# A change to a kernel

A Trainium2 kernel in raw Bass. Each change is traced through the code before it is run; then its result is given, and at the end why.

## The inputs

From the reference program:

~~~python
D_MODEL = 1024
BATCH = 1
SEQ = 256
DEPTH = 1
MIX_WIDTH = D_MODEL
MOBA_HEAD_DIM = 64
MOBA_WIDTH = MIX_WIDTH // 2
MOBA_HEADS = MOBA_WIDTH // MOBA_HEAD_DIM
MOBA_BLOCK = 256
MOBA_TOPK = 3
MOBA_Q_CHUNK = 64
GDN_HEAD_DIM = 128
GDN_WIDTH = MIX_WIDTH - MOBA_WIDTH
GDN_HEADS = GDN_WIDTH // GDN_HEAD_DIM
GDN_CONV = 4
GDN_CHUNK = 64
N_GROUPS = 4
EXPERTS_PER_GROUP = 8
EXPERT_TOPK = 2
EXPERT_FF = D_MODEL // 4
RMS_EPS = 1e-6
IN_SPLITS = (MOBA_WIDTH, MOBA_WIDTH, MOBA_WIDTH, 3 * GDN_WIDTH, GDN_WIDTH, GDN_HEADS, GDN_HEADS)
IN_PROJ_WIDTH = 3 * MOBA_WIDTH + 4 * GDN_WIDTH + 2 * GDN_HEADS
GRID_W = 64
CTX_LEN = 256
HEAD_DIM = 64
A_HEADS = 8
A_KV_HEADS = 2
A_WINDOW = 128
A_BLOCK = 128
B_HEADS = 8
NA_MAX_KH = 8
NA_KW = 16
NA_ROW_BLOCK = 2
A_WIDTH = A_HEADS * HEAD_DIM
A_KV_WIDTH = A_KV_HEADS * HEAD_DIM
B_WIDTH = B_HEADS * HEAD_DIM
MIX_WIDTH_2 = A_WIDTH + B_WIDTH
IN_COLS = A_WIDTH + 2 * A_KV_WIDTH + 3 * B_WIDTH
N_MOD = 6
ROPE_BASE = 10000.0
EPS = 1e-6
def setup_inputs(seed=0):
    out = dict(first_inputs(seed))
    for name, value in second_inputs(seed + 1).items():
        if name != "x":
            out[name + "_2"] = value
    return out
def setup_inputs(seed=0):
    import zlib
    import numpy as np
    out = dict(_drawn_inputs(seed))
    spreads = {}
    factors = {'gdn_norm': 3.549,
     'final_norm': 2.919,
     'b_mod_2': 3.455,
     'norm1_g_2': 6.725,
     'qn_a_2': 8.0,
     'kn_a_2': 8.0,
     'sink_a_2': 8.0,
     'qn_b_2': 8.0,
     'kn_b_2': 8.0,
     'rpb_b_2': 25.646,
     'on_a_2': 13.955,
     'on_b_2': 19.901,
     'norm2_g_2': 3.933}
    for name, (base, spread) in spreads.items():
        noise = np.random.default_rng([zlib.crc32(name.encode()), seed]).standard_normal(out[name].shape)
        drawn = base * np.exp(spread * noise) if base else spread * noise
        out[name] = __import__('jax').numpy.asarray(drawn.astype(out[name].dtype))
    for name, factor in factors.items():
        out[name] = (out[name] * factor).astype(out[name].dtype)
    return out
~~~

## The kernel

This version passes the check below. Parts that the changes do not touch are left out, as marked.

~~~python
from contextlib import ExitStack
import concourse.bass as bass
import numpy as np
from concourse import mybir
F32 = mybir.dt.float32
F32R = mybir.dt.float32r
I32 = mybir.dt.int32
ALU = mybir.AluOpType
ACT = mybir.ActivationFunctionType
AX = mybir.AxisListType.X
P = 128
T = 256
# ... lines 13 to 17 left out
HB = 64
BIG = 1e30
MH, MD = 8, 64
GH, GD = 4, 128
# ... lines 22 to 24 left out
NG, EG, NE, FF = 4, 8, 32, 256
NR = NG + NE
SLOTS = 32
EPG = P // SLOTS
ROUNDS = T // SLOTS
PASSES = NE // EPG
GRID = 64
AH, BH, HD = 8, 8, 64
# ... lines 33 to 46 left out
def constants():
    cols, at = [], {}
    def put(name, a):
        full = np.zeros((P, a.shape[1]), np.float32)
        full[:a.shape[0]] = a
        at[name] = (sum(c.shape[1] for c in cols), a.shape[1])
        cols.append(full)
    i = np.arange(P)
    put("ident", np.eye(P))
    put("neghalf", np.full((P, 16), -0.5))
    put("ident_blocks", np.tile(np.eye(HB), (2, 1)))
    put("upto", (i[:, None] <= i[None, :]).astype(np.float64))
    put("before", (i[:, None] < i[None, :]).astype(np.float64))
    put("ones", np.ones((P, P)))
    put("future", np.where(i[None, :] < i[:, None], BIG, 0.0))
    key = np.arange(T)
    put("causal", np.concatenate([np.where(i[None, :] > i[:, None], -BIG, 0.0),
                                  np.where(key[None, :] > P + i[:, None], -BIG, 0.0)], 1))
    half = np.arange(HB)
    for n in range(LEVELS - 1):
        b = 1 << n
        block = ((half[:, None] // (2 * b) == half[None, :] // (2 * b)) & (half[:, None] // b % 2 == 0)
                 & (half[None, :] // b % 2 == 1))
        put(f"level{n}", np.tile(block.astype(np.float64), (2, 1)))
    put("slots", np.tile(np.tile(np.arange(SLOTS), EPG)[None], (P, 1)))
    put("sum2", np.stack([(i % 32 == 0), (i % 32 == 1)], 1).astype(np.float64))
    put("sumrow", np.tile((i % 32 == 0)[:, None], (1, P)).astype(np.float64))
    q = np.arange(T)
# ... lines 75 to 81 stand in the diff
    ok = ok.reshape(T // GRID, GRID, T)[:, ::-1].reshape(T, T)
    flip = np.kron(np.eye(P // GRID), np.eye(GRID)[::-1])
    put("flip", flip)
    put("columns", np.where(ok, 0.0, -BIG).reshape(NB, P, T).transpose(1, 0, 2).reshape(P, NB * T))
    inv = (1.0 / (np.float32(10000.0) ** (np.arange(16, dtype=np.float32) / np.float32(16)))).astype(np.float32)
    ang = lambda pos: pos.astype(np.float32)[:, None] * inv[None]
    r, c = ang(q // GRID), ang(q % GRID)
    cos = np.concatenate([np.cos(r), np.cos(r), np.cos(c), np.cos(c)], 1)
    sin = np.concatenate([-np.sin(r), np.sin(r), -np.sin(c), np.sin(c)], 1)
    put("cos", cos.reshape(NB, P, HD).transpose(1, 0, 2).reshape(P, NB * HD))
    put("sin", sin.reshape(NB, P, HD).transpose(1, 0, 2).reshape(P, NB * HD))
    put("tie", np.tile(np.concatenate([np.arange(NG, 0, -1), np.arange(EG, 0, -1)])[None], (P, 1)))
    put("epsq", np.full((P, 1), GD * EPS))
    put("epsk", np.full((P, 1), EPS))
    return np.ascontiguousarray(np.concatenate(cols, 1).astype(np.float32)), at
ROWS = {}
# ... lines 98 to 103 left out
def two_blocks(nc, consts, where, i, out):
    with ExitStack() as ctx:
        def sb(name, shape, dt=F32):
            return ctx.enter_context(nc.sbuf_tensor(name, shape, dt))
        def sem(name):
            return ctx.enter_context(nc.semaphore(name))
        C = sb("consts", [P, consts.shape[1]])
        def c(name):
            a, n = where[name]
            return C[:, a:a + n]
# ... lines 114 to 118 left out
        for group in ((("hidden_parts", 2048, [P, 2, 2, 512]), ("unit_parts0", 8192, [P, 2, SLOT]),
# ... lines 120 to 127 left out
            with ExitStack() as place:
                for name, first, shape in group:
                    if first > end:
                        place.enter_context(nc.sbuf_tensor(f"before_{name}", [P, first - end], F32))
# ... lines 132 to 145 left out
        sink = sb("sinks", [P, AH])
        brow = sb("bmod_rows", [6 * KD, P])
        bcol = sb("bmod_cols", [P, 6 * KD])
        col = sb("small", [P, 512])
        csil = sb("silu_cols", [P, KD, 32])
        xjunk = sb("square_junk", [P, 2, 512])
        def ar(a, *dims):
            n = int(np.prod(dims))
            v = arena[:, a:a + n]
            if len(dims) == 1:
                return v
            names = "abcd"[:len(dims)]
            return v.rearrange(f"p ({' '.join(names)}) -> p {' '.join(names)}", **dict(zip(names[1:], dims[1:])))
# ... lines 159 to 191 left out
        first_places = {5: (ar(14848, 2, 512), ar(15872, 2, 512)), 6: (ar(20004, 2, 512), ar(21028, 2, 512)),
                        7: (ar(13312, 2, 512), ar(25636, 2, 512))}
        hTx = ar(0, KD, T)
        E2, PT2 = ar(24740, 4, 512), ar(22052, 4, 512)
        sqo, sqs = ar(4096, 2, 4, P), ar(5120, 4, P)
        oT, h3T = ar(2048, KD, T), ar(0, KD, T)
        hnx = ar(4096, NB, D)
# ... lines 199 to 206 stand in the diff
        fhid, fsg = ar(6144, 2, 512), ar(7168, 2, 512)
        tabs = ar(13824, 4, NB, HD)
        grows = ar(17444, NB, 512)
        PSV = [ctx.enter_context(nc.psum_tensor(f"psv{n}", [P, 512], F32)) for n in range(3)]
        PSA = [ctx.enter_context(nc.psum_tensor(f"psa{n}", [P, 512], F32)) for n in range(3)]
        PSX = [ctx.enter_context(nc.psum_tensor(f"psx{n}", [P, 512], F32)) for n in range(2)]
        rpb_pad = nc.dram_tensor("rpb_pad", (BH, 1024), F32, kind="Internal").ap()
        out_sum_ready, out_sum_added = sem("out_sum_ready"), sem("out_sum_added")
        tokens_gained = sem("tokens_gained")
        route_gained, logits_ready = map(sem, ("route_gained", "logits_ready"))
        halves_scaled, parts_squared = sem("halves_scaled"), sem("parts_squared")
        s_ident, s_const, s_gain, s_gate, s_rows, s_small, s_wr = map(sem, ("s_ident", "s_const", "s_gain", "s_gate", "s_rows", "s_small", "s_wr"))
        s_x = [sem(f"s_x{b}") for b in range(NB)]
        s_ctx, s_fin_bc, s_ffn_bc, s_out = map(sem, ("s_ctx", "s_fin_bc", "s_ffn_bc", "s_out"))
        s_pad0, s_pad1, s_pad2, s_bias_rows, bias_done = map(sem, ("s_pad0", "s_pad1", "s_pad2", "s_bias_rows", "bias_done"))
        v_ready, v_free, a_ready, a_free = map(sem, ("v_ready", "v_free", "a_ready", "a_free"))
        mod_ready, mod_copied = sem("mod_ready"), sem("mod_copied")
        power_req, power_done, dve_chain, act_chain = map(sem, ("power_req", "power_done", "dve_chain", "act_chain"))
        moe_unit_used, moe_onehots_picked = sem("moe_unit_used"), sem("moe_onehots_picked")
        ctx_landed, ctx_ready, ctx_copied = map(sem, ("ctx_landed", "ctx_ready", "ctx_copied"))
        ctx_a_landed, ctx_a_ready, ctx_a_copied = map(sem, ("ctx_a_landed", "ctx_a_ready", "ctx_a_copied"))
        unit_landed = [sem(f"unit_landed{n}") for n in range(NS)]
        expert_landed = [sem(f"expert_landed{n}") for n in range(MU)]
        first_landed = {n: sem(f"first_landed{n}") for n in first_places}
        squares_done, rows_normed, pad_done, silu_done, conv_done, qk_squares_done, qk_normed = map(
            sem, ("squares_done", "rows_normed", "pad_done", "silu_done", "conv_done", "qk_squares_done", "qk_normed"))
        log_decay_done, decay_rows_done, decay_exp_done, decay_arg_done, decay_done, csil_ready, csil_done, softplus_req, softplus_done = map(
            sem, ("log_decay_done", "decay_rows_done", "decay_exp_done", "decay_arg_done", "decay_done", "csil_ready", "csil_done", "softplus_req",
                  "softplus_done"))
        corner_zeroed, s_swapped = sem("corner_zeroed"), sem("s_swapped")
        level_masked, moba_values_done, moba_values_copied = map(sem, ("level_masked", "moba_values_done", "moba_values_copied"))
        moba_max_done, moba_exp_done, moba_probs_done, delta_out_done, first_block_done = map(
            sem, ("moba_max_done", "moba_exp_done", "moba_probs_done", "delta_out_done", "first_block_done"))
        route_exp_req, route_exp_done, chosen_done, trips_ready = map(
            sem, ("route_exp_req", "route_exp_done", "chosen_done", "trips_ready"))
        moe_onehots_done, moe_tokens_ready, moe_tokens_copied, moe_scatter_ready, moe_scatter_copied, moe_gate_up_done, moe_silu_done, moe_hidden_done, moe_hidden_turned, moe_hidden_copied, moe_down_done, moe_down_copied, moe_sums_ready, moe_sums_added = map(
            sem, ("moe_onehots_done", "moe_tokens_ready", "moe_tokens_copied", "moe_scatter_ready", "moe_scatter_copied", "moe_gate_up_done", "moe_silu_done", "moe_hidden_done", "moe_hidden_turned", "moe_hidden_copied", "moe_down_done",
                  "moe_down_copied", "moe_sums_ready", "moe_sums_added"))
        scores2_done, exps2_done, turned2_done, probs2_copied, heads_squared = map(sem, ("scores2_done", "exps2_done", "turned2_done", "probs2_copied", "heads_squared"))
        upper_done, lower_done, columns_split = map(sem, ("upper_done", "lower_done", "columns_split"))
        gates_projected, gates_copied = sem("gates_projected"), sem("gates_copied")
        in1_upper_done, in1_lower_done = sem("in1_upper_done"), sem("in1_lower_done")
        in2_upper_done, in2_lower_done, in2_unit_used, tokens_upper_done, tokens_split = map(
            sem, ("in2_upper_done", "in2_lower_done", "in2_unit_used", "tokens_upper_done", "tokens_split"))
# ... lines 251 to 258 stand in the diff
            sem, ("mlp_bank_ready", "mlp_down_done", "mlp_gate_done", "mlp_hidden_done", "mlp_sum_done", "result_done"))
        ss = col[:, 0:2]
        rstd = col[:, 4:6]
        both_ss, both_rstd = col[:, 0:4], col[:, 4:8]
        gab = col[:, 8:24].rearrange("p (b n) -> p b n", b=NB)
        beta = col[:, 24:32].rearrange("p (b n) -> p b n", b=NB)
        gl = col[:, 32:40].rearrange("p (b n) -> p b n", b=NB)
        Gc = col[:, 40:48].rearrange("p (b n) -> p b n", b=NB)
        gam = col[:, 48:56].rearrange("p (b n) -> p b n", b=NB)
        bgam = col[:, 56:60]
        nbeta = col[:, 60:68].rearrange("p (b n) -> p b n", b=NB)
        kd_arg, kd = col[:, 68:72], col[:, 72:76]
        gt = col[:, 76:100].rearrange("p (n b k) -> p n b k", n=3, b=NB)
        alog = col[:, 100:104]
        mmax = col[:, 104:108]
        msum = col[:, 108:112]
        minv = col[:, 112:116]
        ssg = col[:, 116:124]
        rsg = col[:, 132:140]
        nm2 = col[:, 144:176]
        rs2 = col[:, 176:208]
        den = col[:, 208:240]
# ... lines 281 to 286 stand in the diff
        gates_row = ar(25264, T)
        part_ss = col[:, 456:464]
        trips_i = sb("trips", [P, 2], I32)
        def slot_of(n):
            return ring[:, n % NS, :]
        pre = []
        def unit512(lst, w, c0, ncols=512):
            kk = SLOT // ncols
            for k0 in range(0, KD, kk):
                lst.append((ncols, w[k0 * P:(k0 + kk) * P, c0:c0 + ncols].rearrange("(k p) n -> p k n", p=P)))
# ... lines 297 to 301 left out
        pre.append((8, w_in[:, 3584:3592].rearrange("(k p) n -> p k n", p=P)))
# ... lines 303 to 323 left out
        mod_bank = PSX[1]
# ... lines 325 to 362 left out
        for n in range(FP):
            unit512(post, wg2, n * 256, 256)
            unit512(post, wu2, n * 256, 256)
            post.append((D, wd2[n * 256:(n + 1) * 256, :].rearrange("(k p) n -> p k n", p=P)))
# ... lines 367 to 371 left out
        NORM_AT = {"kca": (16, 2), "kcb": (0, 8), "ka": (20, 2), "qa": (24, 8), "kb": (40, 8), "qb": (0, 8)}
        NORMED = {"kca": 1, "kcb": 2, "ka": 3, "qa": 4, "kb": 5, "qb": 6}
        SQUARED = {"kca": 1, "kcb": 2, "ka": 3, "qa": 4, "kb": 6, "qb": 8}
        def norm_cols(name):
            first, nh = NORM_AT[name]
            return first, 2 * nh
# ... lines 378 to 382 left out
        def in2_view(v):
            return v.rearrange("p (k n) -> p k n", k=4)
        tiles2 = [(b, kind, h) for b in range(NB) for kind in range(2)
                  for h in (PAIRS_A if kind == 0 else range(8))]
        TB = (PSV[0], PSV[1])
        NT = len(tiles2)
# ... lines 389 to 394 stand in the diff
        def mlp_used(q):
            kind, n = mlp[q]
            return (mlp_down_done, n + 1) if kind == 2 else (mlp_bank_ready, 4 * n + 2 + 2 * kind)
        def mlp_behind(n):
            return [q for q in range(3 * n + 2 if n else 3, 3 * n + 5) if q < len(mlp)]
        block = ctx.enter_context(nc.Block())
        at = {}
        freed, freed2 = [], []
        @block.tensor
        def _(pe):
            def split_product(o, l, r, first, last):
                pe.matmul(o, l[0], r[0], start=first, stop=False)
# ... lines 407 to 421 left out
            def unit(k=1):
                nonlocal nu
                got = []
                for _ in range(k):
                    pe.wait_ge(unit_landed[nu % NS], 16 * (nu // NS + 1))
                    ncols, src = pre[nu]
                    got.append(slot_view(nu, ncols, src))
                    nu += 1
                return got
            ident = c("ident")
# ... lines 432 to 437 left out
            def turn(src):
# ... lines 439 to 457 left out
            pe.transpose(bank[:, 0:KD], rows[0:KD, :], ident[0:KD, 0:KD]).then_inc(v_ready, 1)
# ... lines 459 to 531 left out
            pe.transpose(bank[:, N_ROWS:N_ROWS + 6 * KD], brow[:],
                         ident[0:6 * KD, 0:6 * KD]).then_inc(v_ready, 1)
# ... lines 534 to 648 left out
            def moba_turn(h):
# ... lines 650 to 653 left out
                pe.transpose(bank[:, 2 * P:3 * P], mE[:, h % 2, 2 * P:3 * P], ident).then_inc(v_ready, 1)
# ... lines 655 to 917 left out
            def project_rows(n):
                nonlocal nu2
                banks = []
                for r in range(2):
# ... lines 922 to 939 left out
                    freed2.append(in2_used(u_))
            nt = 0
            def turn_heads(name, src_of, heads):
                nonlocal nt
                pe.wait_ge(qk2_normed, NORMED[name])
                for cp in range(0, len(heads), 2):
# ... lines 946 to 948 left out
                    for m, cc in enumerate(heads[cp:cp + 2]):
                        for b in range(NB):
                            mm = pe.transpose(PSV[nt % 3][:, m * T + b * P:m * T + b * P + P], src_of(b, cc), ident)
# ... lines 952 to 954 left out
            turn_heads("kca", lambda b, cc: cA[:, b, 0:128], [0])
            project_rows(3)
            turn_heads("ka", lambda b, cc: pA[:, b, 512:640], [0])
            turn_heads("kcb", lambda b, cc: cB[:, b, cc * P:(cc + 1) * P], [0, 1, 2, 3])
# ... lines 959 to 963 left out
            turn_heads("qa", lambda b, cc: pA[:, b, cc * P:(cc + 1) * P], [0, 1, 2, 3])
            queries_at = nt
            turn_heads("kb", lambda b, cc: pB[:, b, 512 + cc * P:512 + (cc + 1) * P], [0, 1, 2, 3])
            keys_at = nt
            SB = at["SB"] = (PSA[na % 3], PSA[(na + 2) % 3], PSA[(na + 1) % 3], PSV[2])
            def scores2(p):
                steps = []
                for n in (2 * p, 2 * p + 1):
                    if n >= 4:
                        pe.wait_ge(exps2_done, n - 3)
                    b, kind, h = tiles2[n]
                    if kind == 1 and h == 0:
# ... lines 976 to 1020 stand in the diff
                        vs += [cA[:, m, 128 + HD * (h // 4):128 + HD * (h // 4) + HD] for m in range(2)]
                    else:
                        vs = [pB[:, m, 1024 + h * HD:1024 + (h + 1) * HD] for m in range(2)]
                        vs += [cB[:, m, 512 + h * HD:512 + (h + 1) * HD] for m in range(2)]
                    steps.append([(PSX[n // 8 % 2][r0:r0 + HD, c0:c0 + P], vs[m], PT2[:, n % 4, m * P:(m + 1) * P])
                                  for m in range(4)])
                for m, two in enumerate(zip(*steps)):
                    for o_, l_, r_ in two:
                        mm = pe.matmul(o_, l_, r_, start=(m == 0), stop=(m == 3))
                        if m == 3:
                            mm.then_inc(values2_done, 1)
            out_units = [unit2(nu2 + m) for m in range(4)]
            nu2 += 4
            halves = {(0, 0): (SB[0], SB[1]), (0, 1): (PSV[(nv + 2) % 3], PSV[nv % 3]),
                      (1, 0): (PSV[(nv + 1) % 3], SB[2]), (1, 1): (PSX[0], PSX[1])}
            at["halves"] = halves
            def project_out(b, half, kinds=(0, 1)):
                for kind in kinds:
                    for k in range(4 * kind, 4 * kind + 4):
                        mm = pe.matmul(halves[b, half][kind][:], oT[:, k, b * P:(b + 1) * P],
# ... lines 1041 to 1045 left out
            turn_heads("qb", lambda b, cc: pB[:, b, cc * P:(cc + 1) * P], [0, 1, 2, 3])
            pe.wait_ge(mod_copied, MOD_LAST + 1)
            pe.matmul(PSX[1][:], c("sumrow"), t1, start=True, stop=True).then_inc(last_gate_summed, 1)
            pe.wait_ge(heads_copied, keys_at)
            for p in range(NT // 2 + 2):
                if 0 < p < NT // 2:
                    scores2(p)
                if p == 1:
                    pe.wait_ge(heads_copied, nt)
                if p >= 2:
                    if p == NT // 2 + 1:
                        project_out(0, 0, (1,))
                    values2(p - 2)
# ... lines 1059 to 1074 stand in the diff
            project_out(1, 0)
            freed2.extend([(halves_ready, 6)] * 2)
            pe.wait_ge(rows_normed, 6)
            turn_block(hnx, 0)
            h0_at = nv
            at["h", 0] = na
            pe.wait_ge(power_req, HEAD_POWERS[1])
# ... lines 1082 to 1088 left out
            acc = (PSX[0], PSX[1], fv[0], fa[0])
# ... lines 1090 to 1148 left out
        def _(sp):
# ... lines 1150 to 1158 left out
            for name, src in (("attn", v("attn_norm").rearrange("l (c p) -> (l c) p", p=P)),
# ... lines 1160 to 1169 left out
                r0 = ROWS[name]
                if src.shape[1] == HD:
                    sp.dma_start(rows[r0:r0 + 1, :].rearrange("a (t d) -> a t d", t=2),
                                 src.unsqueeze(1).broadcast_to((1, 2, HD))).then_inc(s_rows, 16)
                    continue
                sp.dma_start(rows[r0:r0 + src.shape[0], :], src).then_inc(s_gain if name == "attn" else s_rows, 16)
# ... lines 1176 to 1181 left out
            sp.dma_start(head4[:, 0, :], v("A_log").broadcast_to((P, 4))).then_inc(s_small, 16)
            sp.dma_start(head4[:, 1, :], v("dt_bias").broadcast_to((P, 4))).then_inc(s_small, 16)
            for n, name in enumerate(("qn_a_2", "kn_a_2", "qn_b_2", "kn_b_2")):
                sp.dma_start(qkn[:, n, :], v(name).broadcast_to((P, HD))).then_inc(s_small, 16)
            sp.dma_start(sink[:], v("sink_a_2").broadcast_to((P, AH))).then_inc(s_small, 16)
            for which in range(2):
                c0 = (2 + 3 * which) * D
                sp.dma_start(gbc[:, which, :], v("b_mod_2")[:, c0:c0 + D].broadcast_to((P, D))).then_inc(s_gate, 16)
# ... lines 1190 to 1279 left out
        def _(act):
            na = 0
            nch = 0
            def link(ins):
                nonlocal nch
                nch += 1
                ins.then_inc(act_chain, 1)
                act.wait_ge(act_chain, nch)
# ... lines 1288 to 1297 left out
            def turned(dst, scale=None, shift=None, pairs=(1, 3)):
                for kp in pairs:
                    bank = a_take()
                    for kk in range(2):
# ... lines 1302 to 1307 left out
                        else:
                            ins = act.activation(dst[:, k, :], b_, ACT.Identity, scale=scale[:, k:k + 1],
                                                 bias=shift[:, k:k + 1])
# ... lines 1311 to 1318 left out
            act.activation(row_parts[:, 0], hT, ACT.Copy).then_inc(in1_upper_done, 1)
            def upper1(j):
# ... lines 1321 to 1324 left out
                act.activation(in1_upper[IN1_UPPER[j]][:], slot_of(n), ACT.Copy).then_inc(in1_upper_done, 1)
            def conv_inputs(n):
                bank = a_take()
                act.activation(convin[:, 2 * n:2 * n + 2, 3:], bank[:].rearrange("p (c t) -> p c t", c=2),
                               ACT.Copy).then_inc(a_free, 1)
# ... lines 1330 to 1335 left out
            def moba_inputs(n):
                bank = a_take()
                act.activation(qk[:, 2 * n:2 * n + 2, :], bank[:].rearrange("p (c t) -> p c t", c=2),
                               ACT.Copy).then_inc(a_free, 1)
# ... lines 1340 to 1347 left out
            act.activation(gate_parts[:, 0].rearrange("p k c -> p (k c)"), slot_of(6)[:, 0:KD * 8],
                           ACT.Copy).then_inc(in1_upper_done, 1)
# ... lines 1350 to 1365 left out
            act.activation(gates_row[0:8, :], PSX[0][0:8, 0:T], ACT.Copy).then_inc(gates_copied, 1)
            act.wait_ge(s_const, 16)
            for n in range(4):
                bank = a_take()
                act.activation(sq[:, 2 * n:2 * n + 2, :], bank[:].rearrange("p (c t) -> p c t", c=2), ACT.Sqrt,
                               scale=(float(GD) if n < 2 else 1.0),
                               bias=(c("epsq") if n < 2 else c("epsk"))).then_inc(a_free, 1)
# ... lines 1373 to 1376 left out
            act.activation(alog[:], head4[:, 0, :], ACT.Exp).then_inc(softplus_done, 1)
# ... lines 1378 to 1386 left out
            def x_mod(n):
# ... lines 1388 to 1390 left out
                act.activation(mod_part(n), mod_bank[:], ACT.Copy).then_inc(mod_copied, 1)
            act.wait_ge(log_decay_done, 2)
            for j in range(2):
                act.dma_start(nbeta_swapped[HB * j:HB * j + HB], col[HB - HB * j:P - HB * j, 60:68]).then_inc(s_swapped, 16)
            act.activation(gam[:], Gc[:], ACT.Exp).then_inc(decay_exp_done, 1)
            act.wait_ge(decay_arg_done, 1)
            act.activation(kd[:], kd_arg[:], ACT.Exp).then_inc(decay_exp_done, 1)
            moba_inputs(3)
            act.activation(DU[:], DU[:], ACT.Exp).then_inc(decay_done, 1)
# ... lines 1400 to 1402 left out
            def level_xy(n):
# ... lines 1404 to 1407 left out
                if n == LEVELS - 1:
                    bank = a_take()
                    act.activation(Y[0:HB].rearrange("p b h j -> p (b h) j")[:, :, HB:P], blocks(bank, NB * GH)[0:HB],
                                   ACT.Copy).then_inc(a_free, 1)
                    return
                for odd in range(2 if n > 0 else 0):
                    bank = a_take()
                    act.activation(every_second(Xc, odd), blocks(bank, 4), ACT.Copy).then_inc(a_free, 1)
                if 0 < n < LEVELS - 2:
                    bank = a_take()
                    act.activation(Yc[:], blocks(bank, NB * GH), ACT.Copy).then_inc(a_free, 1)
                    return
                for odd in range(2):
                    bank = a_take()
                    if n == 0:
                        act.activation(every_second(Yc, odd), blocks(bank, 4), ACT.Copy).then_inc(a_free, 1)
# ... lines 1424 to 1429 left out
            def moba_exp(h):
# ... lines 1431 to 1433 left out
                for b in range(NB):
                    s0, n = b * P, (b + 1) * P
                    ins = act.activation(mE[:, h % 2, s0:s0 + n], mS[:, h % 2, s0:s0 + n], ACT.Exp,
                                         bias=mmax[:, 2 * (h % 2) + b:2 * (h % 2) + b + 1],
                                         accum_out=msum[:, 2 * (h % 2) + b:2 * (h % 2) + b + 1])
                ins.then_inc(moba_exp_done, 1)
            def x_moba(pair):
                act.wait_ge(moba_values_done, 2 * pair + 2)
                act.activation(mixT[:, pair, :], PSX[0][:, 0:T], ACT.Copy).then_inc(moba_values_copied, 1)
# ... lines 1443 to 1454 left out
            act.dma_start(ffn_bc, v("ffn_norm").broadcast_to((P, D))).then_inc(s_ffn_bc, 16)
# ... lines 1456 to 1464 left out
            act.dma_start(fin_bc, v("final_norm").unsqueeze(0).broadcast_to((P, D))).then_inc(s_fin_bc, 16)
# ... lines 1466 to 1474 left out
            def a_out(dsts):
                for dst in dsts:
                    bank = a_take()
                    act.activation(dst, bank[:, 0:dst.shape[1]], ACT.Copy).then_inc(a_free, 1)
            act.wait_ge(s_pad2, 16)
            act.wait_ge(route_exp_req, 1)
            act.activation(rt[:, 136:146], rt[:, 136:146], ACT.Exp).then_inc(route_exp_done, 1)
            mXT, mCT, mG, mHT, mY = PSA[0:2], PSV[0], PSV[1], PSV[2], (PSA[2], PSX[0])
            def context_out(b):
                act.wait_ge(ctx_a_ready, b + 1)
                act.activation(cA[:, b, :], mY[b][:, 0:256], ACT.Copy).then_inc(ctx_a_copied, 1)
            def expert_pass(t, first=False, context=None):
                if not first:
                    act.wait_ge(moe_gate_up_done, t)
                for half in range(2):
                    act.wait_ge(moe_tokens_ready, 2 * t + 1 + half)
                    act.activation(XT[:, 4 * half:4 * half + 4, :], mXT[half][:].rearrange("p (k s) -> p k s", k=4),
                                   ACT.Copy).then_inc(moe_tokens_copied, 1)
                def weights_out():
                    act.wait_ge(moe_scatter_ready, t + 1)
                    act.activation(CT[:], mCT[:, 0:NB * P], ACT.Copy).then_inc(moe_scatter_copied, 1)
# ... lines 1496 to 1505 left out
                def rows_out(half):
                    act.wait_ge(moe_down_done, 2 * t + 1 + half)
                    act.activation(Ysb[:, half, :], mY[half][:], ACT.Copy).then_inc(moe_down_copied, 1)
# ... lines 1509 to 1542 left out
            def upper2(n):
# ... lines 1544 to 1548 left out
                act.activation(in2_place(n)[:], slot_of(NPRE + n), ACT.Copy).then_inc(in2_upper_done, 1)
            def rows_out(n, dsts, squared=None):
                for b, dst in enumerate(dsts):
                    bank = a_take()
                    src = bank[:, 0:dst.shape[1]] if len(dst.shape) == 2 else bank[:].rearrange("p (v c d) -> p v c d", c=4, v=2)
                    act.activation(dst, src, ACT.Copy).then_inc(a_free, 1)
# ... lines 1555 to 1560 left out
            def heads_out(dst, scale=None):
                nonlocal nt
                chunks = dst.shape[1]
                for cp in range(0, chunks, 2):
# ... lines 1565 to 1570 left out
                    else:
                        ins = act.activation(dst[:, cp:cp + w_, :], bank, ACT.Copy, scale=scale)
# ... lines 1573 to 1577 left out
            for b in range(NB):
# ... lines 1579 to 1581 left out
                act.activation(token_parts[:, 0, b], hTx[:, :, b * P:(b + 1) * P], ACT.Copy).then_inc(tokens_upper_done, 1)
# ... lines 1583 to 1589 left out
            for b in range(NB):
                bank = a_take()
                act.activation(pA[:, b, 512:768], bank[:, 0:256], ACT.Copy).then_inc(a_free, 1)
# ... lines 1593 to 1601 left out
            heads_out(kcaT, gain_col("kna"))
            upper2(8)
            rows_out(3, [pB[:, b, 0:512] for b in range(NB)], ("qb", [pB[:, b, 0:512] for b in range(NB)]))
            heads_out(kaT)
            heads_out(kcbT, gain_col("knb"))
            act.wait_ge(qk2_normed, NORMED["qa"])
            x_mod(MOD_LAST)
            act.wait_ge(first_block_done, NB)
# ... lines 1610 to 1647 stand in the diff
                act.wait_ge(unit_landed[(NPRE + u_) % NS], 16 * ((NPRE + u_) // NS + 1))
                if q >= 3:
                    act.wait_ge(*mlp_used(q - 3))
                act.activation(unit_parts[q % 3][:, 0, :], slot_of(NPRE + u_), ACT.Copy).then_inc(upper_done, 1)
            act.wait_ge(values2_done, NT)
            for q in range(3):
                upper(q)
# ... lines 1655 to 1669 left out
        def _(dve):
            nv = nch = nrs = nsq = 0
            vec = nc.vector
            def link(ins):
                nonlocal nch
                nch += 1
                ins.then_inc(dve_chain, 1)
                dve.wait_ge(dve_chain, nch)
# ... lines 1678 to 1682 left out
            def rsqrt(src, dst, n, scale=None):
# ... lines 1684 to 1838 left out
            def level_w(n):
                outs = [v_take()[:, 0:4 * HB].rearrange("p (k j) -> p k j", k=4) for _ in range(2)]
                scale = nbeta.rearrange("p b n -> p (b n)")
# ... lines 1842 to 2017 left out
            vec.tensor_tensor(sel[:], g4, s8.unsqueeze(2).broadcast_to((P, NB, NG, EG)), ALU.mult).then_inc(chosen_done, 1)
# ... lines 2019 to 2041 left out
            dve.sem_inc(v_free, 2)
# ... lines 2043 to 2133 left out
            def head_sums(name, srcs):
                nonlocal nrs
                first, nh = NORM_AT[name]
                for b, src in enumerate(srcs):
                    dve.wait_ge(rows2_squared, SQUARED[name] + b)
                    n = 2 * nh // len(srcs)
                    vec.tensor_reduce(ssn[:, first + b * n:first + (b + 1) * n], src, AX, ALU.add).then_inc(rows2_summed, 1)
                dve.wait_ge(rows2_summed, SQUARED[name] + len(srcs) - 1)
                a_, n = norm_cols(name)
                vec.tensor_scalar(rsn[:, a_:a_ + n], ssn[:, a_:a_ + n], 1.0 / HD, EPS, ALU.mult, ALU.add).then_inc(power_req, 1)
# ... lines 2144 to 2147 left out
            def head_scale(name, views, gain=None):
                first, nh = NORM_AT[name]
# ... lines 2150 to 2166 left out
                ins.then_inc(qk2_normed, 1)
# ... lines 2168 to 2181 left out
            head_sums("ka", [sq_rows.rearrange("p b (h d) -> p b h d", d=HD)[:, :, 0:2, :]])
# ... lines 2183 to 2186 left out
            for n in range(2):
                gain, by = qkn[:, n, :], (0.125, 1.0)[n]
                vec.scalar_tensor_tensor(tabs[:, 2 * n], c("cos").rearrange("p (b d) -> p b d", b=NB), by,
                                         gain.unsqueeze(1).broadcast_to((P, NB, HD)), ALU.mult, ALU.mult)
                for w_ in range(2):
                    def part(v_, w__):
                        return v_.rearrange("p (u w s) -> p u w s", u=2, w=2)[:, :, w__, :]
                    for b in range(NB):
                        ins = vec.scalar_tensor_tensor(part(tabs[:, 2 * n + 1, b, :], w_),
                                                       part(c("sin")[:, b * HD:(b + 1) * HD], w_), by,
# ... lines 2197 to 2205 left out
            dve.wait_ge(qk2_normed, NORMED["ka"])
# ... lines 2207 to 2210 left out
            head_sums("qb", [by_heads(sq_rows[:, b, :], 8) for b in range(NB)])
            def mask_bias(b):
                mask = c("columns")[:, b * T:(b + 1) * T].unsqueeze(1).broadcast_to((P, BH, T))
                dve.wait_ge(s_bias_rows, 64 * (b + 1))
                vec.tensor_tensor(bias[b], bias[b], mask, ALU.add).then_inc(bias_done, 1)
            head_scale("qb", [pB[:, b, 0:512] for b in range(NB)])
            def last_gate():
# ... lines 2218 to 2241 stand in the diff
                nrs += 1
                assert nrs == HEAD_POWERS[b]
                vec.tensor_scalar(rs5[:, 2 * b:2 * b + 2], PSX[0][:, 4 * b:4 * b + 4].rearrange("p (k c) -> p k c", c=2)[:, :, 0],
                                  1.0 / 512, EPS, ALU.mult, ALU.add).then_inc(power_req, 1)
            def lower(q):
                dve.wait_ge(upper_done, q + 1)
# ... lines 2248 to 2276 stand in the diff
                xv = xres[:, b, half * 512:half * 512 + 512]
                gate = gbc[:, 0, half * 512:half * 512 + 512]
                for kind in range(2):
                    m = 4 * b + 2 * half + kind
                    dve.wait_ge(halves_ready, m + 1)
                    if m % 4 == 0:
# ... lines 2283 to 2350 left out
        def _(pool):
# ... lines 2352 to 2383 left out
            for name in ("kca", "kcb", "ka", "qa", "kb", "qb"):
                first, n = norm_cols(name)
# ... lines 2386 to 2408 left out
~~~

## The check

Each version is built for the chip and then run in the instruction-level simulator with its race detector on. The run must end, and the outputs must be finite and agree with the reference within bounds. A version can fail by a data race, a semaphore race, a deadlock, NaN or inf, wrong values, a read of memory that it has not written, or a refusal by the build. The simulator fills memory that was never written with NaN and refuses most reads of bytes that still belong to an earlier tile. The race detector takes semaphore waits and drains, with what follows from them, as order. Queue order serves between TensorE's matmuls and transposes, except in the row-tile case below; on another engine it does not order a compute instruction's write after an earlier compute instruction's read, whatever the distance. It also counts as data races, when nothing orders them, two engines on one PSUM bank and 32-partition quadrant, reads included; two matmuls from different row tiles of one tiling mode into one bank and quadrant; and two Pool instructions in which different Q7 cores both read or both write the same 16 partitions, the cores being counted from each operand's start partition. A wait on an engine's compute instruction covers its earlier compute instructions. Most reads of SBUF or PSUM bytes last written under another tensor's name are refused, padding included.

## Change 1, to the kernel above

~~~diff
--- before.py
+++ after.py
@@ -75,7 +75,6 @@
     near = np.where(np.abs(key[None] - q[:, None]) <= 128, 0.0, -BIG)
     edge = np.concatenate([near[0:P, P:T], near[P:T, 0:P]], 1)
     put("window", edge)
-    put("window_swapped", np.roll(edge, GRID, 0))
     qc, kc = q % GRID, key % GRID
     cs = np.clip(qc - 8, 0, GRID - 16)
     ok = (kc[None] >= cs[:, None]) & (kc[None] < cs[:, None] + 16)
@@ -199,8 +198,9 @@
         xgain = ar(24736, NB, D)
         pA = ar(8192, NB, 768)
         pB = ar(9728, NB, 1536)
-        qaT, kaT, qbT, kbT = ar(15360, 4, T), ar(16384, 1, T), ar(16640, 4, T), ar(17664, 4, T)
-        kcaT, kcbT = ar(18688, 1, T), ar(18944, 4, T)
+        keys_a, qaT, keys_b, qbT = ar(15360, 1, 2 * T), ar(15872, 4, T), ar(16896, 4, 2 * T), ar(18944, 4, T)
+        kaT, kcaT, kbT, kcbT = keys_a[:, :, 0:T], keys_a[:, :, T:2 * T], keys_b[:, :, 0:T], keys_b[:, :, T:2 * T]
+        o_scaled, share_cols, share_rows = ar(5632, 512), ar(12800, AH, HD), ar(13312, 512)
         bias = (ar(6144, BH, T), ar(0, BH, T))
         sq_kca, sq_kcb, sq_rows = ar(16384, NB, 128), ar(15360, NB, 512), ar(14336, NB, 512)
         t0, t1 = ar(12800, 512), ar(13312, 512)
@@ -251,8 +251,10 @@
         last_gate_summed, last_gate_added = sem("last_gate_summed"), sem("last_gate_added")
         rows2_squared, rows2_summed, heads_turned, heads_copied = map(
             sem, ("rows2_squared", "rows2_summed", "heads_turned", "heads_copied"))
-        qk2_normed, max2_done, sink_exp_done, probs2_normed, values2_done, values2_copied = map(
-            sem, ("qk2_normed", "max2_done", "sink_exp_done", "probs2_normed", "values2_done", "values2_copied"))
+        qk2_normed, max2_done, sink_exp_done, values2_done, values2_copied = map(
+            sem, ("qk2_normed", "max2_done", "sink_exp_done", "values2_done", "values2_copied"))
+        sinks_shifted, shares_ready, heads_scaled, heads_summed = map(
+            sem, ("sinks_shifted", "shares_ready", "heads_scaled", "heads_summed"))
         sums2_ready, halves_ready, halves_added = map(sem, ("sums2_ready", "halves_ready", "halves_added"))
         mlp_gate_summed, mlp_up_summed = sem("mlp_gate_summed"), sem("mlp_up_summed")
         mlp_bank_ready, mlp_down_done, mlp_gate_done, mlp_hidden_done, mlp_sum_done, result_done = map(
@@ -281,6 +283,8 @@
         ssn = col[:, 240:304]
         rsn = col[:, 368:432]
         mxt = col[:, 432:434]
+        nsink = col[:, 474:482]
+        warm = col[:, 482:483]
         ss5, rs5 = col[:, 440:444], col[:, 448:452]
         nbeta_swapped = col[:, 464:472]
         qnb_col = col[:, 472:473]
@@ -389,6 +393,13 @@
         def stat(n):
             b, kind, h = tiles2[n]
             return kind * 16 + b * 8 + h
+        def stats_of(k):
+            first = stat(8 * k) - tiles2[8 * k][2]
+            return slice(first, first + 8)
+        def turn_at(n):
+            return n + max(0, n - 2) // 8
+        def shares_at(k):
+            return min(8 * k + 10, NT) + k
         mlp = [(0, 0), (1, 0)]
         for n in range(FP):
             mlp += [(m, n + 1) for m in range(2) if n + 1 < FP] + [(2, n)]
@@ -976,45 +987,46 @@
                         pe.wait_ge(bias_done, b + 1)
                     bank = SB[n % 4]
                     if kind == 0:
-                        r0, ch, kch, qT, kT, kcT = HD * (h // 4), h % 4, 0, qaT, kaT, kcaT
-                        plain, masked = (0, P) if b == 0 else (P, 0)
+                        r0 = HD * (h // 4)
+                        st = [(bank[:], qaT[r0:r0 + HD, h % 4, b * P:(b + 1) * P], keys_a[r0:r0 + HD, 0, :], True, True)]
                     else:
-                        r0, ch, kch, qT, kT, kcT = HD * (h % 2), h // 2, h // 2, qbT, kbT, kcbT
-                    q = qT[r0:r0 + HD, ch, b * P:(b + 1) * P]
-                    keys, ckeys = kT[r0:r0 + HD, kch, :], kcT[r0:r0 + HD, kch, :]
-                    if kind == 0:
-                        st = [(bank[:, plain:plain + P], q, keys[:, plain:plain + P], True, True),
-                              (bank[:, masked:masked + P], q, keys[:, masked:masked + P], True, False)]
-                        mask, turn, k0, kn = (c("window_swapped") if n % 2 else c("window"))[:, b * P:(b + 1) * P], ident, masked, P
-                    else:
-                        st = [(bank[:, 0:T], q, keys, True, False)]
-                        mask, turn, k0, kn = bias[b][:, h, :], c("flip"), 0, T
-                    for m in range(2):
-                        i0, o0 = GRID * (m ^ n % 2), GRID * m
-                        st.append((bank[o0:o0 + GRID, k0:k0 + kn], turn[i0:i0 + GRID, i0:i0 + GRID], mask[i0:i0 + GRID],
-                                   False, True))
-                    steps.append(st + [(bank[:, T:2 * T], q, ckeys, True, True)])
+                        r0 = HD * (h % 2)
+                        st = [(bank[:], qbT[r0:r0 + HD, h // 2, b * P:(b + 1) * P], keys_b[r0:r0 + HD, h // 2, :], True, False)]
+                        for m in range(2):
+                            i0, o0 = GRID * (m ^ n % 2), GRID * m
+                            st.append((bank[o0:o0 + GRID, 0:T], c("flip")[i0:i0 + GRID, i0:i0 + GRID],
+                                       bias[b][i0:i0 + GRID, h, :], False, True))
+                    steps.append(st)
                 for two in zip(*steps):
                     for o_, l_, r_, first, last in two:
                         mm = pe.matmul(o_, l_, r_, start=first, stop=last)
                         if two[0] is steps[0][-1]:
                             mm.then_inc(scores2_done, 1)
             def turn2(n):
-                pe.wait_ge(probs2_normed, n + 1)
-                if n >= 2:
-                    pe.wait_ge(probs2_copied, n - 1)
+                pe.wait_ge(exps2_done, n + 1)
+                t = turn_at(n)
+                if t >= 2:
+                    pe.wait_ge(probs2_copied, t - 1)
                 for m in range(4):
-                    mm = pe.transpose(TB[n % 2][:, m * P:(m + 1) * P], E2[:, n % 4, m * P:(m + 1) * P], ident)
+                    mm = pe.transpose(TB[t % 2][:, m * P:(m + 1) * P], E2[:, n % 4, m * P:(m + 1) * P], ident)
+                mm.then_inc(turned2_done, 1)
+            def shares_by_query(k):
+                pe.wait_ge(shares_ready, k + 1)
+                t = shares_at(k)
+                pe.wait_ge(probs2_copied, t - 1)
+                for cc in range(4):
+                    mm = pe.matmul(TB[t % 2][:, cc * P:(cc + 1) * P], share_cols[:, 2 * cc:2 * cc + 2, :], ident,
+                                   start=True, stop=True)
                 mm.then_inc(turned2_done, 1)
             def values2(p):
                 steps = []
                 for n in (2 * p, 2 * p + 1):
-                    pe.wait_ge(probs2_copied, n + 1)
+                    pe.wait_ge(probs2_copied, turn_at(n) + 1)
                     b, kind, h = tiles2[n]
                     if n == 8:
                         pe.wait_ge(last_gate_added, 1)
                     if n % 8 == 0 and n >= 16:
-                        pe.wait_ge(values2_copied, n // 8 - 1)
+                        pe.wait_ge(heads_scaled, n // 8 - 1)
                     r0, c0 = HD * (h % 2), P * (h // 2)
                     if kind == 0:
                         vs = [pA[:, m, 640 + HD * (h // 4):640 + HD * (h // 4) + HD] for m in range(2)]
@@ -1059,16 +1071,19 @@
                 if 1 <= p <= NT // 2:
                     turn2(2 * p - 2)
                     turn2(2 * p - 1)
+                if p % 4 == 1 and p > 4:
+                    shares_by_query(p // 4 - 1)
                 if p == NT // 2 - 1:
                     pe.wait_ge(values2_copied, 2)
                     pe.wait_ge(exps2_done, NT - 2)
                     project_out(0, 0, (0,))
             def square_sums(k):
-                pe.wait_ge(values2_copied, k + 1)
+                pe.wait_ge(heads_summed, k + 1)
                 pe.matmul(PSX[0][:, 2 * k:2 * k + 2], sqs[:, k, :], c("ones")[:, 0:2],
                           start=True, stop=True).then_inc(sums2_ready, 1)
             for k in range(3):
                 square_sums(k)
+            pe.wait_ge(probs2_copied, shares_at(3) + 1)
             project_out(0, 1)
             pe.wait_ge(power_req, HEAD_POWERS[0])
             square_sums(3)
@@ -1610,38 +1625,47 @@
             rows_out(4, [pB[:, b, 1024:1536] for b in range(NB)])
             heads_out(qaT)
             heads_out(kbT, gain_col("knb"))
+            act.activation(warm, sink[:, 0:1], ACT.Exp, scale=0.0)
             heads_out(qbT, qnb_col)
             def head_squares(k):
-                act.wait_ge(values2_done, 8 * (k + 1))
+                act.wait_ge(heads_scaled, k + 1)
                 if k >= 2:
-                    act.wait_ge(values2_copied, k - 1)
-                act.activation(sqo[:, k % 2, :, :], PSX[k % 2][:].rearrange("p (c t) -> p c t", c=4),
+                    act.wait_ge(heads_summed, k - 1)
+                act.activation(sqo[:, k % 2, :, :], o_scaled.rearrange("p (c t) -> p c t", c=4),
                                ACT.Square).then_inc(heads_squared, 1)
             def exps2(n):
                 SB = at["SB"]
                 act.wait_ge(max2_done, n + 1)
-                b, kind, h = tiles2[n]
-                if kind == 0:
-                    act.activation(den[:, stat(n):stat(n) + 1], sink[:, h:h + 1], ACT.Exp,
-                                   bias=nm2[:, stat(n):stat(n) + 1]).then_inc(sink_exp_done, 1)
                 if n >= 4:
-                    act.wait_ge(turned2_done, n - 3)
+                    act.wait_ge(turned2_done, turn_at(n - 4) + 1)
                 act.activation(E2[:, n % 4, :], SB[n % 4][:], ACT.Exp, bias=nm2[:, stat(n):stat(n) + 1],
                                accum_out=rs2[:, stat(n):stat(n) + 1]).then_inc(exps2_done, 1)
-            def probs2(m):
-                act.wait_ge(turned2_done, m + 1)
-                if m >= 4:
-                    act.wait_ge(values2_done, m - 3)
-                act.activation(PT2[:, m % 4, :], TB[m % 2][:], ACT.Copy).then_inc(probs2_copied, 1)
-            for p in range(NT // 2 + 3):
+            def sink_exps(k):
+                act.wait_ge(sinks_shifted, k // 2 + 1)
+                act.activation(den[:, stats_of(k)], den[:, stats_of(k)], ACT.Exp).then_inc(sink_exp_done, 1)
+            def probs2(n):
+                act.wait_ge(turned2_done, turn_at(n) + 1)
+                if n >= 4:
+                    act.wait_ge(values2_done, n - 3)
+                act.activation(PT2[:, n % 4, :], TB[turn_at(n) % 2][:], ACT.Copy).then_inc(probs2_copied, 1)
+            def shares_out(k):
+                act.wait_ge(turned2_done, shares_at(k) + 1)
+                if k >= 1:
+                    act.wait_ge(heads_scaled, k)
+                act.activation(share_rows, TB[shares_at(k) % 2][:], ACT.Copy).then_inc(probs2_copied, 1)
+            for p in range(NT // 2 + 4):
                 if p < NT // 2:
                     exps2(2 * p)
                     exps2(2 * p + 1)
-                if p % 4 == 2 and p > 4:
+                if p % 8 == 3 and p < NT // 2:
+                    sink_exps(p // 4)
+                if p % 4 == 3 and p > 4:
                     head_squares(p // 4 - 1)
                 if 1 <= p <= NT // 2:
                     probs2(2 * p - 2)
                     probs2(2 * p - 1)
+                if p % 4 == 1 and p > 4:
+                    shares_out(p // 4 - 1)
             def upper(q):
                 kind, n = mlp[q]
                 u_ = at["mlp"] + 3 * n + kind
@@ -2218,24 +2242,33 @@
                 dve.wait_ge(last_gate_summed, 1)
                 gv = gbc[:, 1, 512:1024]
                 vec.tensor_tensor(gv, gv, PSX[1][:], ALU.add).then_inc(last_gate_added, 1)
-            def norm_probs(n):
-                b, kind, h = tiles2[n]
-                j = stat(n)
-                dve.wait_ge(exps2_done, n + 1)
-                total = rs2[:, j:j + 1]
-                if kind == 0:
-                    link(vec.tensor_tensor(total, total, den[:, j:j + 1], ALU.add))
+            def shift_sinks(k):
+                vec.tensor_tensor(den[:, stats_of(k)], sink[:], nm2[:, stats_of(k)], ALU.add).then_inc(sinks_shifted, 1)
+            def shares(k):
+                dve.wait_ge(exps2_done, 8 * k + 8)
+                total = rs2[:, stats_of(k)]
+                if k % 2 == 0:
+                    dve.wait_ge(sink_exp_done, k // 2 + 1)
+                    link(vec.tensor_tensor(total, total, den[:, stats_of(k)], ALU.add))
                 link(vec.reciprocal(total, total))
-                vec.tensor_scalar(E2[:, n % 4, :], E2[:, n % 4, :], total, None, ALU.mult).then_inc(probs2_normed, 1)
+                if k >= 1:
+                    dve.wait_ge(turned2_done, shares_at(k - 1) + 1)
+                vec.tensor_copy(share_cols, total.unsqueeze(2).broadcast_to((P, AH, HD))).then_inc(shares_ready, 1)
             def outputs(k):
                 b, kind = divmod(k, 2)
-                dve.wait_ge(heads_squared, k + 1)
-                vec.tensor_reduce(sqs[:, k, :], sqo[:, k % 2, :, :].rearrange("p c t -> p t c"), AX, ALU.add)
+                dve.wait_ge(values2_done, 8 * k + 8)
+                dve.wait_ge(probs2_copied, shares_at(k) + 1)
+                link(vec.tensor_tensor(o_scaled, PSX[k % 2][:], share_rows, ALU.mult))
+                dve.sem_inc(heads_scaled, 1)
                 for cc in range(4):
                     row = ROWS["on_a"] + 4 * kind + cc
-                    ins = vec.tensor_scalar(oT[:, 4 * kind + cc, b * P:(b + 1) * P], PSX[k % 2][:, cc * P:(cc + 1) * P],
+                    ins = vec.tensor_scalar(oT[:, 4 * kind + cc, b * P:(b + 1) * P], o_scaled[:, cc * P:(cc + 1) * P],
                                             vc[:, row:row + 1], None, ALU.mult)
                 ins.then_inc(values2_copied, 1)
+            def head_sums2(k):
+                dve.wait_ge(heads_squared, k + 1)
+                vec.tensor_reduce(sqs[:, k, :], sqo[:, k % 2, :, :].rearrange("p c t -> p t c"), AX,
+                                  ALU.add).then_inc(heads_summed, 1)
             def head_norm(b):
                 nonlocal nrs
                 dve.wait_ge(sums2_ready, 3 + b)
@@ -2248,29 +2281,39 @@
                 kind, n = mlp[q]
                 hi, lo = (unit_parts[q % 3][:, m, :] for m in range(2))
                 vec.tensor_tensor(lo, slot_of(NPRE + at["mlp"] + 3 * n + kind), hi, ALU.subtract).then_inc(lower_done, 1)
-            def max2(n):
-                b, kind, h = tiles2[n]
-                j = stat(n)
-                dve.wait_ge(scores2_done, n + 1)
-                src = at["SB"][n % 4][:]
+            def max2(p):
+                for n in (2 * p, 2 * p + 1):
+                    b, kind, h = tiles2[n]
+                    dve.wait_ge(scores2_done, n + 1)
+                    bank = at["SB"][n % 4]
+                    if kind == 0:
+                        far = bank[:, (1 - b) * P:(2 - b) * P]
+                        link(vec.tensor_tensor(far, far, c("window")[:, b * P:(b + 1) * P], ALU.add))
+                        ins = vec.tensor_reduce(mxt[:, n % 2:n % 2 + 1], bank[:], AX, ALU.max, negate=True)
+                    else:
+                        j = stat(n)
+                        vec.tensor_reduce(nm2[:, j:j + 1], bank[:], AX, ALU.max, negate=True).then_inc(max2_done, 1)
                 if kind == 0:
-                    link(vec.tensor_reduce(mxt[:, n % 2:n % 2 + 1], src, AX, ALU.max))
-                    vec.tensor_scalar(nm2[:, j:j + 1], mxt[:, n % 2:n % 2 + 1], sink[:, h:h + 1], -1.0,
-                                      ALU.max, ALU.mult).then_inc(max2_done, 1)
-                else:
-                    vec.tensor_reduce(nm2[:, j:j + 1], src, AX, ALU.max, negate=True).then_inc(max2_done, 1)
-            for p in range(NT // 2 + 3):
+                    link(ins)
+                    j, h0 = stat(2 * p), tiles2[2 * p][2]
+                    vec.tensor_tensor(nm2[:, j:j + h - h0 + 1:h - h0], mxt, nsink[:, h0:h + 1:h - h0],
+                                      ALU.min).then_inc(max2_done, 2)
+            vec.tensor_scalar(nsink, sink[:], -1.0, None, ALU.mult)
+            for p in range(NT // 2 + 4):
                 if p < NT // 2:
-                    max2(2 * p)
-                    max2(2 * p + 1)
+                    max2(p)
+                    if p % 8 == 3:
+                        shift_sinks(p // 4)
                     if p in (1, 8):
                         mask_bias(p // 8)
                     if p == 2:
                         last_gate()
-                    norm_probs(2 * p)
-                    norm_probs(2 * p + 1)
+                if p % 4 == 0 and p > 0 and p <= NT // 2:
+                    shares(p // 4 - 1)
                 if p % 4 == 2 and p > 4:
                     outputs(p // 4 - 1)
+                if p % 4 == 3 and p > 4:
+                    head_sums2(p // 4 - 1)
             head_norm(0)
             lower(0)
             def add_attention(b, half):
~~~

### Trace

1. Hunks in order.
- Constants: `window_swapped` is dropped.
- Arena: keys and context keys are paired in `keys_a` and `keys_b`; `o_scaled`, `share_cols` and `share_rows` are new.
- Semaphores: `probs2_normed` goes; `sinks_shifted`, `shares_ready`, `heads_scaled`, `heads_summed` come.
- `col`: `nsink` 474:482 and `warm` 482:483.
- Helpers: `stats_of`, `turn_at`, `shares_at`.
- PE: one score matmul over 512 columns, no window matmuls, an extra turn per eight tiles.
- ACT: `warm`, `head_squares` from `o_scaled`, batched `sink_exps`, `shares_out`.
- DVE: `shift_sinks`, `shares`, new `outputs`, `head_sums2`, paired `max2`.

2. Arena places. `keys_a` is 15360..15872, `qaT` ..16896, `keys_b` ..18944, `qbT` ..19968. `o_scaled` is 5632..6144, between `sqs` (ends 5632) and `bias[0]` (starts 6144). `share_cols` is 12800..13312 and `share_rows` 13312..13824, exactly `t0` and `t1`, and `tabs` starts at 13824. Does `kcaT`, now at 15616..15872, hit `sq_kcb` (15360..16384) while DVE still sums it? `turn_heads("kca")` waits only for `NORMED["kca"]` = 1. Whether `head_sums("kcb")` precedes that increment is in the omitted lines, so it stays undecided. The same holds for users of 17152..18944 when `kcbT` is written.

3. `t1` is read by the `sumrow` matmul before PE's main loop, while `shares_out(0)` first writes `share_rows` after `turned2_done` reaches 11, a later PE instruction. That is ordered by `act.wait_ge(turned2_done, shares_at(k) + 1)`.

4. Scores. `keys_a[r0:r0 + HD, 0, :]` is 512 wide, one full bank, with plain keys in 0:256 and context keys in 256:512, as the old two matmuls laid them. For kind 1 the flip matmuls add over columns 0:T with start False, after a start over the whole bank. The other half is complete from the first matmul. For kind 0 DVE adds the window to `far = bank[:, (1 - b) * P:(2 - b) * P]`: block 0 masks 128:256 and block 1 masks 0:128, matching the old `masked` values. One PSUM input and fp32 output are legal.

5. Turn numbers. `turn_at(0..9)` = 0..9 and `shares_at(0)` = 10; `turn_at(10)` = 11. Middle: `turn_at(17)` = 18, `shares_at(1)` = 19, `turn_at(18)` = 20. Last: `turn_at(31)` = 34 and `shares_at(3)` = min(34, 32) + 3 = 35. PE issues the shares at p = 5, 9, 13, 17 after `turn2(2p-1)`, and ACT copies them at the same p. The counts agree.

6. Is there a cycle of waits? `shares(0)` at DVE p=4 needs `exps2_done` 8, from ACT p=3. It also needs `sink_exp_done` 1, from ACT p=3, which needs `sinks_shifted` 1 from DVE p=3. PE p=5 needs `shares_ready` 1, given. `outputs(0)` at DVE p=6 needs `values2_done` 8 (PE p=5) and `probs2_copied` 11 (ACT p=5). ACT p=7 squares after `heads_scaled` 1, and `head_sums2(0)` follows at DVE p=7. `values2` at n=16 (p=10) wants `heads_scaled` 1. The tail has `outputs(3)` at p=18 and `head_squares(3)` and `head_sums2(3)` at p=19, inside range(20). No cycle appears.

7. `o_scaled` reuse. `outputs(1)` at p=10 overwrites what `head_squares(0)` read; `head_sums2(0)` at p=7 waited for `heads_squared` 1. DVE's own earlier reads precede several `link` waits. The read after the write inside `outputs` is held by `link(...)`.

8. `nsink` is written with no link, but the first `max2(0)` link on the window add covers it before the `ALU.min` reads it. `mxt` is covered by `link(ins)` on the second reduce. Slices: assuming pairs h0 and h0+4 (the `PAIRS_A` definition is left out, the row tiles by `h // 4` suggest it), `j:j+5:4` has two columns. The min of negated values is the negated max, as before. `max2_done` rises by 2 once per kind 0 pair, so the tile counts agree.

9. `shift_sinks(k)` reads `nm2[:, stats_of(k)]`. Who holds it behind the last writer? Trip p=3: `max2(3)` handles tiles 6 and 7, kind 0, b 0. It ends with `link(ins)` and then `vec.tensor_tensor(nm2[:, j:...], mxt, nsink..., ALU.min).then_inc(max2_done, 2)`. That last write has no link. The next DVE instruction, since `p % 8 == 3`, is `vec.tensor_tensor(den[:, stats_of(k)], sink[:], nm2[:, stats_of(k)], ALU.add)`. It reads nm2 columns 0..7, two of which the min just wrote. DVE does not wait on `max2_done`, `dve_chain` or anything else in between.

10. Could queue order serve? The Trainium skill's VectorE page says the pipeline flush does not make a same-engine read after write safe, with stale values measured for consecutive ops. The checker accepts only waits and drains outside TensorE. The earlier pairs' columns are covered by the later links; only those of tiles 6 and 7 are exposed. At p=11, `stats_of(2)` = 8:16 meets the same gap with tiles 22 and 23.

11. Remaining places. `shares` links the add and the reciprocal before `share_cols` reads `total`. The write of `share_cols` waits for the previous share turn. `sink_exps` waits for `sinks_shifted`. `warm` reads `sink`; its landing wait is in omitted lines, though ACT is already behind DVE norms through `heads_turned`. PSX reads in `outputs` follow `values2_done`, and refilling waits for `heads_scaled`, incremented after the link.

12. Weighing. Turn counts, waits and arithmetic hold up. The arena overlaps of step 2 remain unseen possibilities. The unguarded read of `nm2` by `shift_sinks(0)` right behind its writer on VectorE is present on every schedule and comes early in the attention loop. The forecast is a data race between the `ALU.min` write and the `shift_sinks` read.

Verdict before the run: it fails with a data race (chance of passing: 6 in 100).

### Result

The version failed with a data race.

~~~text
RaceCondition: Single-core race (core 0)
READ(small) without proper synchronization with prior op WRITE(small) which is DVE instruction #540, but this READ is only synchronized with DVE instructions through #539.
Prior Instruction I-6563 : DVE TensorTensor out=[dt.float32@small_set+147:[[512, 128], [3, 2]]] in=[dt.float32@small_set+432:[[512, 128], [1, 2]], dt.float32@small_set+477:[[512, 128], [3, 2]]] op=AluOpType.min  update:S[max2_done]+=2
Current Instruction I-6564 : DVE TensorTensor out=[dt.float32@small_set+208:[[512, 128], [1, 8]]] in=[dt.float32@sinks_set:[[8, 128], [1, 8]], dt.float32@small_set+144:[[512, 128], [1, 8]]] op=AluOpType.add  update:S[sinks_shifted]++1
~~~

## Trying a fix

Step 9 found it: WRITE #540 is `max2(3)`'s `ALU.min` into columns 147 and 150 of `small`; the READ is `shift_sinks(0)` taking 144:152, covered only through #539. A wait on `max2_done` at 8 * k + 8 in `shift_sinks` also mends trip 11.

~~~diff
--- before.py
+++ after.py
@@ -2244,4 +2244,5 @@
                 vec.tensor_tensor(gv, gv, PSX[1][:], ALU.add).then_inc(last_gate_added, 1)
             def shift_sinks(k):
+                dve.wait_ge(max2_done, 8 * k + 8)
                 vec.tensor_tensor(den[:, stats_of(k)], sink[:], nm2[:, stats_of(k)], ALU.add).then_inc(sinks_shifted, 1)
             def shares(k):
~~~

After trip 3 `max2_done` stands at 8, after trip 11 at 24, and the calls have k = 0 and 2, so both waits are met by earlier VectorE instructions and complete the `nm2` writes. No deadlock follows, and later increments come after the wait. Reuse of `o_scaled`, `mxt` and `share_cols` recounts as guarded. A fault hidden further on, in the share banks or the tail over left-out arena users, is the main risk. Chance of passing: 77 in 100.

The patched version passed the check.

The run confirms that one wait in `shift_sinks` was enough for the check; it was not run on a chip. The patch cures the fault and adds no more order than needed: 8 and 24 are the counts after the last min of each group. No other printed place shows the same slip. The arena users in left-out lines, which the forecast named as a risk, raised no report.

## Why change 1 failed

A semaphore increment orders nothing until something waits for it. The rule comes from the message and from the Trainium skill's VectorE page, which reports stale same-engine reads measured on trn2 between consecutive operations without a semaphore. Before the change only ScalarE's exponentials read these maxima, behind `act.wait_ge(max2_done, n + 1)`. A chip could take stale maxima into the sink terms of two heads (not run).

The trace in hindsight. The forecast was right. Steps 9 and 10 decided it: "That last write has no link" is the pair that the message reports.

Step 8 guessed its stride: "pairs h0 and h0+4" and `j:j+5:4` are false for this pair. The message prints step 3 from column 147 and from `nsink` column 477, so the heads are 3 and 6 and the slice is `j:j+4:3`. It still has two columns, so the finding stands. The step did mark `PAIRS_A` as left out.

Two details are also false, without bearing on the finding. Step 4 says "the old two matmuls" for `keys_a`, but kind 0 had three score matmuls before the change: plain keys, masked keys and context keys. Step 5 places every share turn after `turn2(2p-1)`, but at p = 17 PE calls no `turn2`; the last turn before it is `turn2(31)` at p = 16. The layout and the counts hold.

Steps 2 and 11 rested on left-out lines for the arena overlaps and the landing of `sink`. The patched version leaves both alone and passes, which settles them for the simulator only.

To carry over. When a per-tile VectorE statistic becomes a batched read over several tiles, check that the last tile's write, not only the earlier ones, is covered by a wait or a drain before the batch reads it.
